# A change to a kernel

A Trainium2 kernel in Tile. Each change is traced through the code before it is run; then its result is given, and at the end why.

## The inputs

From the reference program:

~~~python
D_MODEL = 1024
BATCH = 1
SEQ = 1024
DEPTH = 1
DEC_BATCH = 8
DEC_SEQ = 1
PAST_LEN = 1024
PAGE_SIZE = 128
H_RET = 4
DK_RET = D_MODEL // 8
DV_RET = D_MODEL // 8
RET_WIDTH = H_RET * DV_RET
H_DIFF = 4
DH_DIFF = D_MODEL // 16
DV_DIFF = 2 * DH_DIFF
DIFF_WIDTH = H_DIFF * DV_DIFF
MIX_WIDTH = RET_WIDTH + DIFF_WIDTH
IN_SPLITS = (H_RET * DK_RET, H_RET * DK_RET, H_RET * DV_RET, RET_WIDTH,
             H_DIFF * 2 * DH_DIFF, H_DIFF * 2 * DH_DIFF, H_DIFF * DV_DIFF)
IN_WIDTH = sum(IN_SPLITS)
D_FF = ((8 * D_MODEL // 3 + 127) // 128) * 128
CONV_W = 3
RET_CHUNK = 128
Q_BLOCK = 128
EPS = 1e-6
NEG_INF = -1e30
kernel_name = "hybrid_retention_diffattn_convffn_step"
_drawn_inputs = setup_inputs
def setup_inputs(seed: int = 0) -> dict:
    key = jax.random.key(seed)
    ks = jax.random.split(key, 24)
    f32 = jnp.float32
    n_pages = PAST_LEN // PAGE_SIZE
    n_pool = (5 * DEC_BATCH * n_pages + 3) // 4
    nrm = lambda k, shape, s: jax.random.normal(k, shape, f32) * s
    perm = jax.random.permutation(ks[0], n_pool)[:DEC_BATCH * n_pages]
    return {
        'x_prompt': nrm(ks[1], (BATCH, SEQ, D_MODEL), 1.0),
        'x_sample': nrm(ks[2], (DEC_BATCH, DEC_SEQ, D_MODEL), 1.0),
        'state_ret': nrm(ks[3], (DEPTH, DEC_BATCH, H_RET, DK_RET, DV_RET), 0.5),
        'cache_k': nrm(ks[4], (DEPTH, n_pool, PAGE_SIZE, H_DIFF, 2, DH_DIFF), 1.0),
        'cache_v': nrm(ks[5], (DEPTH, n_pool, PAGE_SIZE, H_DIFF, DV_DIFF), 1.0),
        'state_conv': nrm(ks[6], (DEPTH, DEC_BATCH, CONV_W - 1, D_FF), 1.0),
        'page_table': perm.reshape(DEC_BATCH, n_pages).astype(jnp.int32),
        'norm_mix_pre': 1.0 + nrm(ks[7], (DEPTH, D_MODEL), 0.02),
        'norm_mix_post': 1.0 + nrm(ks[8], (DEPTH, D_MODEL), 0.02),
        'w_in': nrm(ks[9], (DEPTH, D_MODEL, IN_WIDTH), D_MODEL ** -0.5),
        'w_o': nrm(ks[10], (DEPTH, MIX_WIDTH, D_MODEL), MIX_WIDTH ** -0.5),
        'lambda_q1': nrm(ks[11], (DEPTH, DH_DIFF), 0.1),
        'lambda_k1': nrm(ks[12], (DEPTH, DH_DIFF), 0.1),
        'lambda_q2': nrm(ks[13], (DEPTH, DH_DIFF), 0.1),
        'lambda_k2': nrm(ks[14], (DEPTH, DH_DIFF), 0.1),
        'subln_g': 1.0 + nrm(ks[15], (DEPTH, DV_DIFF), 0.02),
        'norm_ffn_pre': 1.0 + nrm(ks[16], (DEPTH, D_MODEL), 0.02),
        'norm_ffn_post': 1.0 + nrm(ks[17], (DEPTH, D_MODEL), 0.02),
        'w_ffn_in': nrm(ks[18], (DEPTH, D_MODEL, 2 * D_FF), D_MODEL ** -0.5),
        'conv_w': nrm(ks[19], (DEPTH, CONV_W, D_FF), CONV_W ** -0.5),
        'conv_b': nrm(ks[20], (DEPTH, D_FF), 0.01),
        'w_ffn_out': nrm(ks[21], (DEPTH, D_FF, D_MODEL), D_FF ** -0.5),
    }
def setup_inputs(seed=0):
    import zlib
    import numpy as np
    out = dict(_drawn_inputs(seed))
    spreads = {}
    factors = {'norm_mix_post': 3.628,
     'subln_g': 4.24,
     'norm_ffn_pre': 2.974,
     'norm_ffn_post': 4.963,
     'conv_b': 8.0}
    for name, (base, spread) in spreads.items():
        noise = np.random.default_rng([zlib.crc32(name.encode()), seed]).standard_normal(out[name].shape)
        drawn = base * np.exp(spread * noise) if base else spread * noise
        out[name] = __import__('jax').numpy.asarray(drawn.astype(out[name].dtype))
    for name, factor in factors.items():
        out[name] = (out[name] * factor).astype(out[name].dtype)
    return out
~~~

## The kernel

This version passes the check below. Parts that the changes do not touch are left out, as marked.

~~~python
import math
from contextlib import ExitStack
import concourse.bass as bass
import concourse.tile as tile
from concourse import mybir
from concourse.bass import ds
from concourse._compat import with_exitstack
F32 = mybir.dt.float32
F32R = mybir.dt.float32r
I32 = mybir.dt.int32
AF = mybir.ActivationFunctionType
ALU = mybir.AluOpType
AX = mybir.AxisListType
PS = bass.MemoryType.PSUM
DR = bass.MemoryType.DRAM
P = 128
D = 1024
T = 1024
NS = 8
TT = T + NS
SEG = TT // 3
YN = 256
YS = (TT - YN) // 2
ND = D // P
DFF = 2816
NF = DFF // P
H = 4
NPAGE = 8
NPOOL = 80
EPS = 1e-6
LAM0 = 0.8 - 0.6 * math.exp(0.0)
RSC = 128.0 ** -0.5
C_ID, C_ONE, C_KD, C_EV, C_OD, C_M8, C_SEL, C_M2, C_NH = 0, 128, 256, 260, 261, 262, 270, 302, 430
C_W = 438
def col_blocks(n):
    return [(c, min(P, n - c)) for c in range(0, n, P)]
D_RATE, R_RATE, K_PACE, V_PACE = 1.42, 0.88, 3.0, 2.35
PG_BUFS, AHEAD, TAIL = 4, 2, 2
V_AHEAD, V_POOL = 3, (1,)
WARM = 11
@with_exitstack
def step_kernel(ctx: ExitStack, tc: tile.TileContext, gam, g128, xT, w_in, w_o, w_f, w_y, norms, ngb, cst, subln,
# ... lines 43 to 45 left out
    def opened(name, side="left"):
        cm = tc.tile_pool(name=name, bufs=1, side=side, reuse_waits="tile")
        return cm, cm.__enter__()
    def closed(*cms):
        for cm in cms:
            cm.__exit__(None, None, None)
    c_cm, cp = opened("consts")
    w_cm, wp = opened("weights")
    sp_cm, sp = opened("segs", "right")
    dp = ctx.enter_context(tc.tile_pool(name="spill", bufs=1, space=DR))
    qa = ctx.enter_context(tc.tile_pool(name="banks", bufs=1, space=PS))
    NB = {"mm": 2, "S": 3, "t": 2, "o": 1}
    def bank(tag, name):
        return qa.tile([P, 512], F32, tag=tag, bufs=NB[tag], name=name)
    def bank4(tag, name):
        return bank(tag, name).rearrange("p (a b) -> p a b", b=P)
    gn = cp.tile([P, 4, ND], F32, name="gn")
    nc.scalar.dma_start(gn, norms)
    ct = cp.tile([P, C_W], F32, name="ct")
    nc.scalar.dma_start(ct, cst)
    ident = ct[:, C_ID:C_ID + P]
    ones = ct[:, C_ONE:C_ONE + P]
    nh = ct[:, C_NH:C_NH + 8]
    ones_r = cp.tile([P, P], F32R, name="ones_r")
    nc.vector.tensor_copy(ones_r, ones)
    x1d = dp.tile([P, ND, TT], F32, name="x1d")
    md = [dp.tile([P, TT], F32, name=f"md{i}") for i in range(8)]
    warm = cp.tile([P, 1], F32, name="warm")
# ... lines 74 to 76 left out
    def load_w(src):
        raw = wp.tile([P, ND, P], F32, tag="wraw", bufs=2, name="wraw")
        raw_dmas.append(nc.sync.dma_start(raw, src).ins)
        return raw
    def split_w(raw, pl=None, tag="", parts=1, bufs=2):
        pl = pl or wp
        hi = pl.tile([P, ND, P], F32R, tag="wh" + tag, bufs=bufs, name="wh")
        lo = pl.tile([P, ND, P], F32R, tag="wl" + tag, bufs=bufs, name="wl")
        for i in range(parts):
            k = slice(i * ND // parts, (i + 1) * ND // parts)
            nc.scalar.activation(hi[:, k], raw[:, k], AF.Copy)
            nc.vector.tensor_tensor(lo[:, k], raw[:, k], hi[:, k].bitcast(F32), ALU.subtract)
        return hi, lo
    def prod3(ps, wh, wl, ah, al, order, n0, n1, first=True, last=True):
        for i, k in enumerate(order):
            nc.tensor.matmul(ps, lhsT=wh[:, k, :], rhs=ah[:, k, n0:n1], start=(first and i == 0), stop=False)
            nc.tensor.matmul(ps, lhsT=wh[:, k, :], rhs=al[:, k, n0:n1], start=False, stop=False)
            nc.tensor.matmul(ps, lhsT=wl[:, k, :], rhs=ah[:, k, n0:n1], start=False,
                             stop=(last and i == len(order) - 1))
    def rstd_1(pl, acc):
        n = acc.shape[1]
        blks = col_blocks(n)
        nb = len(blks)
        n1 = bank("t", "n1")[:, 0:nb]
        nc.vector.memset(n1[:, nb - 1:nb], 0.0)
        for b, (c, w) in enumerate(blks):
            nc.tensor.matmul(n1[0:w, b:b + 1], lhsT=acc[:, c:c + w], rhs=ones[:, 0:1], start=True, stop=True)
        ms = pl.tile([P, nb], F32, tag="ms", bufs=2, name="ms")
        nc.vector.tensor_scalar(ms, n1, 1.0 / D, EPS, ALU.mult, ALU.add)
        rr = pl.tile([P, nb], F32, tag="rr", bufs=2, name="rr")
        nc.gpsimd.tensor_tensor(rr, ms, nh[:, 0:nb], ALU.pow)
        rs = pl.tile([P, 2, nb], F32R, tag="rs", bufs=2, name="rs")
        nc.vector.tensor_copy(rs[:, 0, :], rr)
        nc.vector.tensor_tensor(rs[:, 1, :], rr, rs[:, 0, :].bitcast(F32), ALU.subtract)
        dg = pl.tile([P, 2, n], F32R, tag="dg", bufs=1, name="dg")
        for b, (c, w) in enumerate(blks):
            for i in range(2):
                nc.vector.tensor_scalar(dg[:, i, c:c + w], ident[:, 0:w], rs[:, i, b:b + 1].bitcast(F32), None,
                                        ALU.mult)
        return dg
    def rstd_2(dg):
        n = dg.shape[2]
        bc = bank("t", "bc")[:, 0:n]
        for i in range(2):
            nc.tensor.matmul(bc, lhsT=ones_r, rhs=dg[:, i, :], start=(i == 0), stop=(i == 1))
        return bc
    def new_acc(pl, bufs=1, n=SEG):
        return pl.tile([P, n], F32, tag="acc", bufs=bufs, name="acc")
    def add_sq(pl, acc, src, first, eng, dve=False, bufs=3):
        if first:
            nc.scalar.activation(acc, src, AF.Square)
        else:
            sq = pl.tile([P, acc.shape[1]], F32, tag="sq", bufs=bufs, name="sq")
            if dve:
                nc.vector.tensor_tensor(sq, src, src, ALU.mult)
            else:
                nc.scalar.activation(sq, src, AF.Square)
            eng.tensor_tensor(acc, acc, sq, ALU.add)
    pa_cm, pa = opened("pa")
    px_cm, px = opened("px")
    wz = px.tile([P, 512], mybir.dt.bfloat16, name="wz")
    nc.vector.memset(wz, 0.0)
    wps = bank("t", "wps")
    for _ in range(WARM):
        nc.tensor.matmul(wps, lhsT=wz[:, 0:P], rhs=wz, start=True, stop=True)
    def aux(shape=None, name="aux", dt=F32):
        return pb.tile(shape or [P, TT], dt, tag="aux", bufs=8, name=name)
    rbc = pa.tile([P, TT], F32, name="rbc")
    raws = [wp.tile([P, ND, P], F32, tag="wraw", bufs=2, name="wraw") for _ in range(2)]
    raws.append(px.tile([P, ND, P], F32, name="wraw"))
    xraw = [px.tile([P, ND, SEG], F32, name=f"xraw{s}") for s in range(3)]
# ... lines 148 to 157 left out
    zs = pa.tile([P, 28, NS], F32, name="zs")
    nc.gpsimd.memset(zs, 0.0)
    xhl, accs = [], []
    def prep_x(s):
        a = sp.tile([P, ND, SEG + 2], F32R, tag="seg", bufs=6, name="xh")
        b = sp.tile([P, ND, SEG + 2], F32R, tag="seg", bufs=6, name="xl")
        for k in range(ND):
            nc.scalar.activation(a[:, k, 0:SEG], xraw[s][:, k, :], AF.Identity, scale=gn[:, 0, k:k + 1])
            nc.vector.scalar_tensor_tensor(b[:, k, 0:SEG], xraw[s][:, k, :], gn[:, 0, k:k + 1],
                                           a[:, k, 0:SEG].bitcast(F32), ALU.mult, ALU.subtract)
        xhl.append((a, b))
    def squares_x(s):
        acc = new_acc(px)
        for k in range(ND):
            add_sq(px, acc, xraw[s][:, k, :], k == 0, nc.gpsimd, dve=(k % 4 == 3))
        return acc
    def x_rstd(s, dg):
        bc = rstd_2(dg)
        nc.vector.tensor_copy(rbc[:, s * SEG:(s + 1) * SEG], bc)
    Z = {}
    seen = set()
    def z_unit(e, s, w, ps):
        prod3(ps, *w, *xhl[s], range(ND), 0, SEG)
    def z_evac(e, s, ps):
        scale = 0.125 if 16 <= e < 20 else (RSC if 4 <= e < 8 else 1.0)
        if e not in Z:
            Z[e] = pa.tile([P, TT], F32, tag="zT", bufs=8, name="z")
        seen.add((e, s))
        z = Z[e]
        sl = slice(s * SEG, (s + 1) * SEG)
        nc.vector.scalar_tensor_tensor(z[:, sl], ps, scale, rbc[:, sl], ALU.mult, ALU.mult)
        if 12 <= e < 16:
            nc.scalar.activation(z[:, sl], z[:, sl], AF.Silu)
        if s == 2:
            nc.gpsimd.tensor_copy(zs[:, e, :], z[:, T:TT])
            if 20 <= e < 24:
                nc.scalar.dma_start(kT[e - 20], z)
            if 24 <= e < 28:
                nc.scalar.dma_start(vT[e - 24], z)
# ... lines 197 to 199 left out
    for s in range(3):
# ... lines 201 to 204 left out
        if s == 0:
            for k in range(ND):
                for i in range(2):
                    prod3(units[i][2], *w3[i], *xhl[0], [k], 0, SEG, first=(k == 0), last=(k == ND - 1))
            z_unit(head[2], 0, w3[2], units[2][2])
            dg = rstd_1(px, squares_x(0))
        else:
            for i, (e, _, ps) in enumerate(units):
                z_unit(e, s, w3[i], ps)
                if i == 1:
                    x_rstd(s - 1, dg)
                    for p in pend:
                        z_evac(*p)
                    pend = []
            if s == 1:
                dg = rstd_1(px, squares_x(1))
        pend += units
    w_next = split_w(load_w(w_in[17]))
    raw_next = load_w(w_in[21])
    def x_last(dg):
        x_rstd(2, dg)
        for p in pend:
            z_evac(*p)
    LATE = {}
    def tail_a():
        nonlocal pb, pd, pk, msd, nlam, lcol, gs
        pb_cm, pb = opened("pb")
        pd_cm, pd = opened("pd")
        LATE["pk"], pk = opened("pk", "right")
        LATE.update(pb=pb_cm, pd=pd_cm)
        msd = pb.tile([P, 4, NS], F32, name="msd")
        lam_t = aux([P, 4, 64], name="lam_t")
        nc.scalar.dma_start(lam_t, lams)
        lsc = aux([P, 64], name="lsc")
        ld = pa.tile([P, 2], F32, name="ld")
        for i in range(2):
            nc.vector.tensor_tensor_reduce(lsc, lam_t[:, 2 * i, :], lam_t[:, 2 * i + 1, :], 1.0, 0.0,
                                           ALU.mult, ALU.add, ld[:, i:i + 1])
        le = pa.tile([P, 2], F32, name="le")
        nc.scalar.activation(le, ld, AF.Exp)
        nlam = pa.tile([P, 1], F32, name="nlam")
        nc.vector.scalar_tensor_tensor(nlam, le[:, 1:2], LAM0, le[:, 0:1], ALU.subtract, ALU.subtract)
        lcol = pa.tile([P, 1], F32, name="lcol")
        nc.vector.scalar_tensor_tensor(lcol, ct[:, C_OD:C_OD + 1], nlam, ct[:, C_EV:C_EV + 1],
                                       ALU.mult, ALU.add)
        gs = pa.tile([P, 1], F32, name="gs")
        nc.scalar.dma_start(gs, subln)
    pb = pd = pk = msd = nlam = lcol = gs = None
    def m_out(name):
        return pb.tile([P, TT], F32, tag="mt", bufs=1, name=name)
    def transpose4(src, evac):
        tp = bank4("t", "tp")
        for i, a in enumerate(src):
            nc.tensor.transpose(tp[:, i, :], a, ident)
        evac(tp[:, 0:len(src), :])
    def blocks(z, g):
        return [z[:, (4 * g + i) * P:(4 * g + i + 1) * P] for i in range(4)]
    def sub_norm(on, n, c=1.0):
        ss = pa.tile([P, n], F32, tag="ss", bufs=2, name="ss")
        for i in range(n):
            sq = pb.tile([P, P], F32, tag="sqn", bufs=2, name="sqn")
            nc.scalar.activation(sq, on[:, i, :], AF.Square, accum_out=ss[:, i:i + 1])
        nc.vector.tensor_scalar(ss, ss, 1.0 / (c * c * P), EPS / (c * c), ALU.mult, ALU.add)
        rr = pa.tile([P, n], F32, tag="rrn", bufs=2, name="rrn")
        nc.gpsimd.tensor_tensor(rr, ss, nh[:, 0:n], ALU.pow)
        nc.vector.tensor_tensor(on, on, rr.unsqueeze(2).broadcast_to([P, n, P]), ALU.mult)
    def diff_head(h):
        zq, zk, zv = Z.pop(16 + h), Z.pop(20 + h), Z.pop(24 + h)
        bias = aux([P, 1024], name="bias")
        nc.sync.dma_start(bias, alibi[h])
        lo_h, hi_h = slice(0, 64), slice(64, 128)
        ks = [pd.tile([P, 1024], F32R, name=f"ks{m}", tag=f"ks{m}") for m in range(2)]
        qs = [pd.tile([P, 1024], F32R, name=f"qs{m}", tag=f"qs{m}") for m in range(2)]
        kl = pd.tile([P, 1024], F32R, name="kl", tag="kl")
        ql = aux([P, 1024], name="ql", dt=F32R)
        nc.scalar.activation(qs[0], zq[:, 0:T], AF.Copy)
        nc.scalar.activation(ks[0], zk[:, 0:T], AF.Copy)
        nc.vector.tensor_tensor(ql, zq[:, 0:T], qs[0].bitcast(F32), ALU.subtract)
        nc.vector.tensor_tensor(kl, zk[:, 0:T], ks[0].bitcast(F32), ALU.subtract)
        nc.sync.dma_start(ks[1][lo_h].bitcast(F32), ks[0][hi_h].bitcast(F32))
        nc.sync.dma_start(ks[1][hi_h].bitcast(F32), ks[0][hi_h].bitcast(F32))
        nc.sync.dma_start(qs[1][hi_h].bitcast(F32), qs[0][hi_h].bitcast(F32))
        nc.sync.dma_start(qs[1][lo_h].bitcast(F32), ql[hi_h].bitcast(F32))
        nc.sync.dma_start(ks[0][hi_h].bitcast(F32), ks[0][lo_h].bitcast(F32))
        nc.sync.dma_start(qs[0][hi_h].bitcast(F32), ql[lo_h].bitcast(F32))
        vn = zv[:, 0:T].rearrange("p (a b) -> p a b", b=P)
        for g in range(2):
            transpose4(blocks(zv, g), lambda tp: nc.scalar.activation(vn[:, 4 * g:4 * g + 4, :], tp, AF.Copy))
        yield
        A = {}
        R0 = {}
        OP = {}
        def score(i, m, n0, w, pt, mn):
            r = slice(64 * m, 64 * m + 64)
            n1 = min(w, n0 + 512)
            sps = bank("S", "sps")[:, 0:n1 - n0]
            q = slice(i * P, (i + 1) * P)
            nc.tensor.matmul(sps, lhsT=qs[m][:, q], rhs=ks[m][:, n0:n1], start=True, stop=False)
            nc.tensor.matmul(sps, lhsT=qs[m][r, q], rhs=kl[r, n0:n1], start=False, stop=True)
            mo = pa.tile([P, 1], F32, tag="mn", bufs=6, name="mn")
            nc.vector.tensor_tensor_reduce(pt[:, n0:n1], sps, bias[:, 1024 - w + n0:1024 - w + n1],
                                           -1.0, mn, ALU.add, ALU.min, mo)
            return mo
        def tr(i):
            p0, p1 = A[i]
            for j0 in range(0, i + 1, 4):
                nj = min(4, i + 1 - j0)
                transpose4([p0[:, (j0 + j) * P:(j0 + j + 1) * P] for j in range(nj)],
                           lambda tp: nc.scalar.activation(
                               p1[:, j0 * P:(j0 + nj) * P].rearrange("p (a b) -> p a b", b=P), tp, AF.Copy))
        def av_mm(i):
            g, il = divmod(i, 4)
            if il == 0:
                OP[g] = bank4("o", "ops")
            _, at = A.pop(i)
            for j in range(i + 1):
                nc.tensor.matmul(OP[g][:, il, :], lhsT=at[:, j * P:(j + 1) * P], rhs=vn[:, j, :],
                                 start=(j == 0), stop=(j == i))
        def post1(g):
            on = pb.tile([P, 4, P], F32, tag="on", bufs=1, name="on")
            nc.vector.tensor_tensor(on, OP.pop(g), R0[g].unsqueeze(2).broadcast_to([P, 4, P]), ALU.mult)
            sub_norm(on, 4, 1.0 - LAM0)
            return on
        def post2(g, on):
            transpose4([on[:, i, :] for i in range(4)],
                       lambda tp: nc.scalar.activation(
                           mt[:, 512 * g:512 * g + 512].rearrange("p (a b) -> p a b", b=P), tp,
                           AF.Identity, scale=gs))
        on0 = None
        mt = m_out("mtd")
        for i in range(8):
            w = (i + 1) * P
            if i > 1:
                tr(i - 2)
            if i % 4 == 0:
                R0[i // 4] = pa.tile([P, 4], F32, tag="r0", bufs=2, name="r0")
            sm = pa.tile([P, 2], F32, tag="sm", bufs=4, name="sm")
            pm_ = []
            for m in range(2):
                pt = aux([P, 1024], name="pt")
                mn = score(i, m, 0, w, pt, 3e38)
                if m == 1 and i > 1:
                    av_mm(i - 2)
                    if i == 5:
                        on0 = post1(0)
                if w > 512:
                    mn = score(i, m, 512, w, pt, mn)
                nc.scalar.activation(pt[:, 0:w], pt[:, 0:w], AF.Exp, bias=mn, scale=-1.0,
                                     accum_out=sm[:, m:m + 1])
                pm_.append(pt)
            p0, p1 = pm_
            rs = pa.tile([P, 2], F32, tag="rs", bufs=4, name="rs")
            nc.vector.reciprocal(rs, sm)
            nc.vector.tensor_copy(R0[i // 4][:, i % 4:i % 4 + 1], rs[:, 0:1])
            cf = pa.tile([P, 1], F32, tag="cf", bufs=4, name="cf")
            nc.vector.scalar_tensor_tensor(cf, sm[:, 0:1], nlam, rs[:, 1:2], ALU.mult, ALU.mult)
            nc.vector.scalar_tensor_tensor(p0[:, 0:w], p1[:, 0:w], cf, p0[:, 0:w], ALU.mult, ALU.add)
            A[i] = (p0, p1)
            yield
            if i == 6:
                post2(0, on0)
        tr(6)
        av_mm(6)
        yield
        tr(7)
        av_mm(7)
        on1 = post1(1)
        yield
        yield
        post2(1, on1)
        nc.sync.dma_start(md[4 + h][:, 0:T], mt[:, 0:T])
        yield
    PR = {}
    def pr_tile(shape, name, dt=F32, **kw):
        return PR["pool"].tile(shape, dt, name=name, **kw)
    def sample_attention():
        ptt = pk.tile([1, NS * NPAGE], I32, name="ptt")
# ... lines 382 to 385 left out
        q8 = pk.tile([NS, 512], F32, tag="qb", bufs=2, name="q8")
        nc.scalar.activation(q8, q_ps[0:NS, :], AF.Copy)
        q8d = dp.tile([NS, 512], F32, name="q8d")
        nc.sync.dma_start(q8d, q8)
        sc = pk.tile([P, NPAGE, H, 32], F32, tag="sc", name="sc")
        nc.gpsimd.memset(sc, 0.0)
        pz = pk.tile([P, H, 32], F32, tag="s5", bufs=3, name="pz")
        nc.gpsimd.memset(pz, 0.0)
        vd = pk.tile([P, H, 32], F32, tag="s5", bufs=3, name="vd")
        nc.gpsimd.memset(vd, 0.0)
        ez = pk.tile([P, 40], F32, name="ez")
# ... lines 397 to 399 left out
        def page(i):
            src = kpool if i < NS * NPAGE else vpool
            i %= NS * NPAGE
            with ExitStack() as es:
                if not page_dmas:
                    es.enter_context(tc.issue_after(raw_dmas[6]))
                if len(page_dmas) >= 8:
                    es.enter_context(tc.issue_after(page_dmas[-8]))
                reg = nc.sync.value_load(ptt[0:1, i:i + 1], min_val=0, max_val=NPOOL - 1)
            pg = pk.tile([P, H, P], F32, name="pg", tag="pg", bufs=PG_BUFS)
            page_dmas.append(nc.sync.dma_start(pg, src[ds(reg, 1)].rearrange("a p h e -> (a p) h e")).ins)
            return pg
        def qrow(b):
            qb = pk.tile([P, 512], F32, tag="qb", bufs=2, name="qb")
            nc.sync.dma_start(qb, q8d[b:b + 1, :].broadcast_to([P, 512]))
            return qb
# ... lines 416 to 418 left out
        def get(ahead):
            while len(pages) < ahead + 1 and todo:
                pages.append(page(todo.pop(0)))
            return pages.pop(0)
        yield
        q_next = qrow(0)
        held = None
        def reduce_page(kp, b, p):
            nc.vector.tensor_reduce(sc[:, p, :, 2 * b:2 * b + 2], kp.rearrange("p h (m e) -> p h m e", m=2),
                                    AX.X, ALU.add)
# ... lines 429 to 445 left out
        ps = sc.rearrange("p a h c -> p (a h c)")
        mna = 3e38
        for g in range(2):
# ... lines 449 to 451 left out
            bis = pk.tile([P, 512], F32, tag="qb", bufs=2, name="bis")
            nc.sync.dma_start(bis, alibi_s[:, 512 * g:512 * g + 512])
            mo = pa.tile([P, 1], F32, tag="mn", bufs=6, name="mna")
# ... lines 455 to 461 left out
        sv = pk.tile([P, 8], F32, name="sv")
# ... lines 463 to 465 left out
        nc.scalar.activation(ps, ps, AF.Exp, bias=mns, scale=-1.0, accum_out=sma)
        nc.scalar.activation(pnw, snb, AF.Exp, bias=mns, scale=1.0)
# ... lines 468 to 471 left out
        selc = pk.tile([P, 32], F32, name="selc")
        nc.vector.tensor_scalar(selc, ct[:, C_SEL:C_SEL + 32], cfs, None, ALU.mult)
        dx = pk.tile([P, 128], F32, tag="s5", bufs=3, name="dx")
# ... lines 475 to 482 left out
        at = pk.tile([P, NPAGE, NS, H], F32, name="at")
# ... lines 484 to 487 left out
        vx = pk.tile([P, P], F32, tag="s5", bufs=3, name="vx")
# ... lines 489 to 491 left out
        on_s = pk.tile([P, 1, P], F32, tag="s5", bufs=3, name="on_s")
# ... lines 493 to 507 left out
        for b0 in range(0, NS, 2):
            accs_v = [pk.tile([P, H, P], F32, tag="qb", bufs=2, name="acc_v") for _ in range(2)]
# ... lines 510 to 539 left out
    def ret_head(h):
        zq, zk, zv = Z.pop(h), Z.pop(4 + h), Z.pop(8 + h)
# ... lines 542 to 548 left out
        for g in range(2):
            aps = bank4("S", "aps")
            for i in range(4):
                c = slice((4 * g + i) * P, (4 * g + i + 1) * P)
                nc.tensor.matmul(aps[:, i, :], lhsT=zk[:, c], rhs=zq[:, c], start=True, stop=True)
            nc.vector.tensor_tensor(att[:, 4 * g:4 * g + 4, :], aps, rd[:, 0:1, :].broadcast_to([P, 4, P]),
                                    ALU.mult)
        for g in range(2):
            transpose4(blocks(zv, g), lambda tp: nc.scalar.activation(vn[:, 4 * g:4 * g + 4, :], tp, AF.Copy))
        yield
        for g in range(2):
            transpose4(blocks(zk, g), lambda tp: nc.scalar.activation(
                kn[:, 4 * g:4 * g + 4, :], tp, AF.Identity, scale=ct[:, C_KD + h:C_KD + h + 1]))
        nc.gpsimd.tensor_tensor(qd, qd, rd[:, 1:2, :].broadcast_to([P, 8, P]), ALU.mult)
        yield
        st = aux([P, 8, P], name="st")
        for g in range(2):
# ... lines 566 to 569 left out
            for i in range(4):
# ... lines 571 to 573 left out
                else:
                    nc.vector.scalar_tensor_tensor(st[:, c, :], st[:, c - 1, :], g128[h], kvp[:, i, :],
                                                   ALU.mult, ALU.add)
        nc.scalar.dma_start(rsp[h], st[:, 7, :])
        qs, ks, vs = zs[:, h, :], zs[:, 4 + h, :], zs[:, 8 + h, :]
        q8 = PR["q8"]
        for j in range(2):
# ... lines 581 to 613 left out
        on = att
# ... lines 615 to 652 left out
    def sides():
        for h in range(H):
            while not all((e, 2) in seen for e in (16 + h, 20 + h, 24 + h)):
                yield
            yield from diff_head(h)
        closed(LATE["pd"])
        PR["cm"], PR["pool"] = opened("pr")
        PR["q8"] = pr_tile([P, NS, 32], "q8")
        nc.gpsimd.memset(PR["q8"], 0.0)
        for h in range(H):
            while not all((e, 2) in seen for e in (h, 4 + h, 8 + h)):
                yield
            yield from ret_head(h)
    def stage_m(s, ks):
        n = SEG if s < 2 or ks[0] < 4 else SEG - NS
        ms = PR["pool"].tile([P, 4, SEG], F32, tag="ms", bufs=2, name="ms")
        for i, k in enumerate(ks):
            nc.sync.dma_start(ms[:, i, 0:n], md[k][:, s * SEG:s * SEG + n])
        return ms
    side = sides()
    credit = pages_due = 0.0
    blocks_left = [17, 21, 25, 18, 19, 22, 26, 23, 27] + \
        [e for h in range(H) for e in (4 + h, h, 8 + h, 12 + h)]
    done = 3
    for n, e in enumerate(blocks_left):
# ... lines 678 to 683 left out
        for s in range(3):
            ps = bank(("mm", "mm", "S" if "pool" in PR else "mm")[s], "ps_in")[:, 0:SEG]
            z_unit(e, s, w, ps)
            if n == 0 and s == 0:
                dg = rstd_1(px, squares_x(2))
            if n == 0 and s == 1:
                x_last(dg)
                closed(px_cm)
                tail_a()
            z_evac(e, s, ps)
            if done >= 4:
                credit += D_RATE if e >= 16 else R_RATE
                while credit >= 1.0:
                    next(side, None)
                    credit -= 1.0
            if e == 19 and s == 2:
                PR["pager"] = sample_attention()
            if "pager" in PR:
                pages_due += V_PACE if "v" in PR else K_PACE
                while pages_due >= 1:
                    pages_due -= 1
                    if next(PR["pager"], 0) == 0:
                        del PR["pager"]
                        break
        done += 1
    order = [4, 5, 6, 7, 0, 1, 2, 3]
    mhl = [[sp.tile([P, ND, SEG + 2], F32R, tag="seg", bufs=6, name=n) for n in ("mh", "ml")] for _ in range(3)]
    def split_m(s, src, k0, nk, c0=0, n=SEG):
        a, b = mhl[s]
        o = (slice(None), slice(k0, k0 + nk), slice(c0, c0 + n))
        nc.scalar.activation(a[o], src, AF.Copy)
        nc.vector.tensor_tensor(b[o], src, a[o].bitcast(F32), ALU.subtract)
    def split_last(s):
        split_m(s, PR["last"][:, s * SEG:(s + 1) * SEG].unsqueeze(1), 3, 1)
    first = {}
# ... lines 719 to 750 left out
    def norms_stage(s, acc, mix):
        yield
        dg = rstd_1(pw, acc)
        yield
        yield
        bc = rstd_2(dg)
        x1 = pw.tile([P, ND, SEG], F32, tag="x1", name="x1")
# ... lines 758 to 768 left out
        yield
        dg = rstd_1(pw, acc2)
        yield
        yield
        bc = rstd_2(dg)
        a = sp.tile([P, ND, SEG + 2], F32R, tag="seg", bufs=6, name="hh")
        b = sp.tile([P, ND, SEG + 2], F32R, tag="seg", bufs=6, name="hl")
        if s == 0:
            zt = pw.tile([P, ND, 2], F32, name="zt")
# ... lines 778 to 783 left out
        for d in range(ND):
            t = pw.tile([P, SEG], F32, tag="sq", bufs=3, name="ht")
# ... lines 786 to 796 left out
    for s in range(3):
        mh, ml = mhl[s]
        acc = new_acc(pw, 2)
        mix = []
        for d in range(ND):
# ... lines 802 to 811 left out
            mx = pw.tile([P, SEG], F32, tag="mix", bufs=8, name="mix")
# ... lines 813 to 822 left out
    cwt = ft.tile([P, NF, 3], F32, name="cwt")
    nc.scalar.dma_start(cwt, cw)
    cbt = ft.tile([P, NF], F32, name="cbt")
    nc.scalar.dma_start(cbt, cb)
    sct = ft.tile([P, NF, NS, 2], F32, name="sct")
    nc.scalar.dma_start(sct, sconv)
    gsm = ft.tile([P, NF, NS], F32, name="gsm")
    usm = ft.tile([P, NF, NS], F32, name="usm")
    cpt = ft.tile([P, NF, 2], F32, name="cpt")
    def bank_f(name):
        nonlocal rot
        rot += 1
        return bank(("mm", "S", "S", "mm", "S", "o")[rot % 6], name)
    def ffn_in(j, s, wg, wu):
# ... lines 837 to 842 left out
        c = ft.tile([P, SEG], F32, tag="c", bufs=3, name="c")
# ... lines 844 to 854 left out
    def wpair(j):
        where = (ft, "2") if j % 2 else (None, "")
        return split_w(load_w(w_f[j]), *where), split_w(load_w(w_f[NF + j]), *where)
    def ffn_samples():
        sc1 = ft.tile([P, NF, NS], F32, name="sc1")
        sc2 = ft.tile([P, NF, NS], F32, name="sc2")
# ... lines 861 to 875 left out
    a01 = f1.tile([P, NF, 2 * SEG], F32, name="a01")
# ... lines 877 to 883 left out
    for _ in chain:
# ... lines 885 to 887 left out
    a2 = f2.tile([P, NF, SEG], F32, name="a2")
    av.append(a2)
    for _ in ffn_in(0, 2, *wj[0]):
        pass
    w_next = wpair(2)
    for _ in ffn_in(1, 2, *wj[1]):
# ... lines 894 to 904 left out
    py_cm, py = opened("py", "right")
    def finish(part, acc, fv, x1):
        dg = rstd_1(py, acc)
        yield
        bc = rstd_2(dg)
        bs = py.tile([P, YS], F32, tag="bs", name="bs")
        nc.scalar.activation(bs, bc, AF.Copy)
        yield
        for d in range(ND):
            nc.vector.tensor_tensor(fv[:, d, :], fv[:, d, :], bs, ALU.mult)
            nc.gpsimd.tensor_tensor(x1[:, d, :], x1[:, d, :], fv[:, d, :], ALU.add)
            nc.sync.dma_start(yT[part, :, d, :], x1[:, d, :])
            yield
    def split_y(raw, pl=None, bufs=2):
        pl = pl or wp
        wh = pl.tile([P, 2, 512], F32R, tag="wh", bufs=bufs, name="wyh")
        wl = pl.tile([P, 2, 512], F32R, tag="wl", bufs=bufs, name="wyl")
        nc.scalar.activation(wh, raw, AF.Copy)
        nc.vector.tensor_tensor(wl, raw, wh.bitcast(F32), ALU.subtract)
        return wh, wl
    def split_a(n, srcs):
        ah = py.tile([P, n], F32R, tag="ah", bufs=4, name="ah")
        al = py.tile([P, n], F32R, tag="al", bufs=4, name="al")
        c = 0
        for src in srcs:
            o = slice(c, c + src.shape[1])
            c += src.shape[1]
            nc.scalar.activation(ah[:, o], src, AF.Copy)
            nc.vector.tensor_tensor(al[:, o], src, ah[:, o].bitcast(F32), ALU.subtract)
        return ah, al
    def load_t(part, g, f):
        raw = wp.tile([P, 2, 512], F32, tag="wraw", bufs=2, name="wyraw")
        nc.sync.dma_start(raw, w_y[g, f // 2])
        src = lambda i: ([a01[:, i, 0:YS]] if part == 0 else [a01[:, i, YS:2 * SEG], a2[:, i, YN:SEG]])
        return (*split_y(raw), [split_a(YS, src(f + i)) for i in range(2)])
    def load_n(f):
        pl, bufs = (py, 1) if f % 3 == 1 else (wp, 2)
        raw = pl.tile([P, 2, 512], F32, tag="wraw", bufs=bufs, name="wyraw")
        nc.sync.dma_start(raw, w_y[:, f // 2, :, f % 2].rearrange("g p c -> p g c"))
        return (*split_y(raw, pl, bufs), split_a(YN, [a2[:, f, 0:YN]]))
    loads = iter([(load_t, (p, g, f)) for p in range(2) for g in range(2) for f in range(0, NF, 2)]
                 + [(load_n, (f,)) for f in range(NF)])
    def load_next():
        f, args = next(loads, (None, None))
        return f(*args) if f else None
    chain = None
    y_next = load_next()
    for part in range(2):
        x1 = py.tile([P, ND, YS], F32, tag="x1", bufs=2, name="x1y")
# ... lines 954 to 958 left out
        fv = py.tile([P, ND, YS], F32, tag="fv", bufs=2, name="fv")
        acc = new_acc(py, 2, YS)
        for g in range(2):
            pss = [bank(t, "ps_y")[:, 0:YS] for t in (("S", "S", "mm", "mm"), ("S", "o", "t", "mm"))[g]]
            def step(f, i, d, wh, wl, ah, al):
                w = slice(d * P, d * P + P)
                nc.tensor.matmul(pss[d], lhsT=wh[:, i, w], rhs=ah, start=(f == 0), stop=False)
                nc.tensor.matmul(pss[d], lhsT=wh[:, i, w], rhs=al, start=False, stop=False)
                nc.tensor.matmul(pss[d], lhsT=wl[:, i, w], rhs=ah, start=False, stop=(f == NF - 1))
# ... lines 968 to 990 left out
    gb = py.tile([P, D], F32, name="gb")
    nc.sync.dma_start(gb, ngb)
    xt = py.tile([P, ND, YN], F32, tag="x1", bufs=2, name="xt")
    nc.sync.dma_start(xt, x1d[:, :, 2 * SEG:2 * SEG + YN])
    xn = py.tile([P, 2, D], F32, tag="x1", bufs=2, name="xn")
    fn = py.tile([P, 2, D], F32, tag="fv", bufs=2, name="fn")
    sn = py.tile([P, 2, 4], F32, name="sn")
    psn = [[bank(t, "ps_n") for t in ts] for ts in (("S", "S"), ("mm", "o"))]
    def step_n(f, b, c, wh, wl, ah, al):
        t = slice(b * P, b * P + P)
        nc.tensor.matmul(psn[b][c], lhsT=ah[:, t], rhs=wh[:, c], start=(f == 0), stop=False)
        nc.tensor.matmul(psn[b][c], lhsT=ah[:, t], rhs=wl[:, c], start=False, stop=False)
        nc.tensor.matmul(psn[b][c], lhsT=al[:, t], rhs=wh[:, c], start=False, stop=(f == NF - 1))
# ... lines 1004 to 1006 left out
        wh, wl, a = y_next.pop(0)
# ... lines 1008 to 1020 left out
    for _ in chain:
        pass
    for b in range(2):
        for c in range(2):
# ... lines 1025 to 1027 left out
            sq = py.tile([P, 512], F32, tag="sq", bufs=2, name="sqy")
# ... lines 1029 to 1051 left out
    hh, bb, mm = r // 32, (r % 32) // 2, r % 2
# ... lines 1053 to 1080 left out
def kernel(**inputs):
# ... lines 1082 to 1089 left out
    def cols(v):
        return v.reshape(-1, P).T
    def blk(w):
        kk, n = w.shape
        return w.reshape(kk // P, P, n // P, P).transpose(2, 1, 0, 3)
# ... lines 1095 to 1120 left out
    for n, v in ins.items():
        v = np.ascontiguousarray(v)
        arrays["in_" + n] = v
        args.append(nc.dram_tensor("in_" + n, v.shape, _mybir.dt.from_np(v.dtype), kind="ExternalInput").ap())
    for n, shape in outs.items():
        args.append(nc.dram_tensor("out_" + n, shape, _mybir.dt.float32, kind="ExternalOutput").ap())
# ... lines 1127 to 1142 left out
~~~

## The check

Each version is built for the chip and then run in the instruction-level simulator with its race detector on. The run must end, and the outputs must be finite and agree with the reference within bounds. A version can fail by a data race, a semaphore race, a deadlock, NaN or inf, wrong values, a read of memory that it has not written, or a refusal by the build. The simulator fills memory that was never written with NaN and refuses most reads of bytes that still belong to an earlier tile. Tile gives a tile its slot at its first write; tiles of one tag take their slots in the order in which the code first writes them, while other ready work may be reordered; a deadlock over slots is found when the kernel is built.

## Change 1, to the kernel above

~~~diff
--- before.py
+++ after.py
@@ -34,7 +34,7 @@
 C_W = 438
 def col_blocks(n):
     return [(c, min(P, n - c)) for c in range(0, n, P)]
-D_RATE, R_RATE, K_PACE, V_PACE = 1.42, 0.88, 3.0, 2.35
+D_RATE, E_RATE, R_RATE, K_PACE, V_PACE = 1.55, 0.85, 0.5, 1.1, 0.85
 PG_BUFS, AHEAD, TAIL = 4, 2, 2
 V_AHEAD, V_POOL = 3, (1,)
 WARM = 11
@@ -108,12 +108,11 @@
         rs = pl.tile([P, 2, nb], F32R, tag="rs", bufs=2, name="rs")
         nc.vector.tensor_copy(rs[:, 0, :], rr)
         nc.vector.tensor_tensor(rs[:, 1, :], rr, rs[:, 0, :].bitcast(F32), ALU.subtract)
-        dg = pl.tile([P, 2, n], F32R, tag="dg", bufs=1, name="dg")
-        for b, (c, w) in enumerate(blks):
-            for i in range(2):
-                nc.vector.tensor_scalar(dg[:, i, c:c + w], ident[:, 0:w], rs[:, i, b:b + 1].bitcast(F32), None,
-                                        ALU.mult)
-        return dg
+        dg = pl.tile([P, 2 * nb, P], F32R, tag="dg", bufs=1, name="dg")
+        nc.vector.tensor_tensor(dg, ident.unsqueeze(1).broadcast_to([P, 2 * nb, P]),
+                                rs.bitcast(F32).rearrange("p a b -> p (a b)").unsqueeze(2)
+                                .broadcast_to([P, 2 * nb, P]), ALU.mult)
+        return dg.rearrange("p (a b) c -> p a (b c)", a=2)[:, :, 0:n]
     def rstd_2(dg):
         n = dg.shape[2]
         bc = bank("t", "bc")[:, 0:n]
@@ -132,6 +131,8 @@
             else:
                 nc.scalar.activation(sq, src, AF.Square)
             eng.tensor_tensor(acc, acc, sq, ALU.add)
+    fixed = tc.manual_schedule(engines={mybir.EngineType.PE})
+    fixed.__enter__()
     pa_cm, pa = opened("pa")
     px_cm, px = opened("px")
     wz = px.tile([P, 512], mybir.dt.bfloat16, name="wz")
@@ -207,17 +208,18 @@
                 for i in range(2):
                     prod3(units[i][2], *w3[i], *xhl[0], [k], 0, SEG, first=(k == 0), last=(k == ND - 1))
             z_unit(head[2], 0, w3[2], units[2][2])
-            dg = rstd_1(px, squares_x(0))
+            acc = squares_x(0)
         else:
             for i, (e, _, ps) in enumerate(units):
                 z_unit(e, s, w3[i], ps)
+                if i == 0:
+                    dg = rstd_1(px, acc)
                 if i == 1:
                     x_rstd(s - 1, dg)
                     for p in pend:
                         z_evac(*p)
                     pend = []
-            if s == 1:
-                dg = rstd_1(px, squares_x(1))
+            acc = squares_x(s)
         pend += units
     w_next = split_w(load_w(w_in[17]))
     raw_next = load_w(w_in[21])
@@ -268,43 +270,58 @@
         rr = pa.tile([P, n], F32, tag="rrn", bufs=2, name="rrn")
         nc.gpsimd.tensor_tensor(rr, ss, nh[:, 0:n], ALU.pow)
         nc.vector.tensor_tensor(on, on, rr.unsqueeze(2).broadcast_to([P, n, P]), ALU.mult)
-    def diff_head(h):
-        zq, zk, zv = Z.pop(16 + h), Z.pop(20 + h), Z.pop(24 + h)
+    ready = {}
+    def diff_prep(h):
+        zq, zk = Z.pop(16 + h), Z.pop(20 + h)
         bias = aux([P, 1024], name="bias")
         nc.sync.dma_start(bias, alibi[h])
         lo_h, hi_h = slice(0, 64), slice(64, 128)
         ks = [pd.tile([P, 1024], F32R, name=f"ks{m}", tag=f"ks{m}") for m in range(2)]
         qs = [pd.tile([P, 1024], F32R, name=f"qs{m}", tag=f"qs{m}") for m in range(2)]
-        kl = pd.tile([P, 1024], F32R, name="kl", tag="kl")
-        ql = aux([P, 1024], name="ql", dt=F32R)
+        kl = [pd.tile([P, 1024], F32R, name="kl0", tag="kl"), aux([P, 1024], name="kl1", dt=F32R)]
+        ql = zq[:, 0:T].bitcast(F32R)
+        nc.scalar.activation(ks[0], zk[:, 0:T], AF.Copy)
         nc.scalar.activation(qs[0], zq[:, 0:T], AF.Copy)
-        nc.scalar.activation(ks[0], zk[:, 0:T], AF.Copy)
+        nc.vector.tensor_tensor(kl[0], zk[:, 0:T], ks[0].bitcast(F32), ALU.subtract)
         nc.vector.tensor_tensor(ql, zq[:, 0:T], qs[0].bitcast(F32), ALU.subtract)
-        nc.vector.tensor_tensor(kl, zk[:, 0:T], ks[0].bitcast(F32), ALU.subtract)
         nc.sync.dma_start(ks[1][lo_h].bitcast(F32), ks[0][hi_h].bitcast(F32))
         nc.sync.dma_start(ks[1][hi_h].bitcast(F32), ks[0][hi_h].bitcast(F32))
         nc.sync.dma_start(qs[1][hi_h].bitcast(F32), qs[0][hi_h].bitcast(F32))
+        nc.sync.dma_start(kl[1][lo_h].bitcast(F32), kl[0][hi_h].bitcast(F32))
+        nc.sync.dma_start(kl[1][hi_h].bitcast(F32), kl[0][hi_h].bitcast(F32))
         nc.sync.dma_start(qs[1][lo_h].bitcast(F32), ql[hi_h].bitcast(F32))
         nc.sync.dma_start(ks[0][hi_h].bitcast(F32), ks[0][lo_h].bitcast(F32))
+        nc.sync.dma_start(kl[0][hi_h].bitcast(F32), kl[0][lo_h].bitcast(F32))
         nc.sync.dma_start(qs[0][hi_h].bitcast(F32), ql[lo_h].bitcast(F32))
+        ready[h] = (ks, qs, kl, bias)
+    def have(*es):
+        return all((e, 2) in seen for e in es)
+    def diff_head(h):
+        if h not in ready:
+            diff_prep(h)
+            yield
+        ks, qs, kl, bias = ready.pop(h)
+        zv = Z.pop(24 + h)
         vn = zv[:, 0:T].rearrange("p (a b) -> p a b", b=P)
         for g in range(2):
             transpose4(blocks(zv, g), lambda tp: nc.scalar.activation(vn[:, 4 * g:4 * g + 4, :], tp, AF.Copy))
-        yield
+            yield
         A = {}
         R0 = {}
         OP = {}
-        def score(i, m, n0, w, pt, mn):
-            r = slice(64 * m, 64 * m + 64)
-            n1 = min(w, n0 + 512)
-            sps = bank("S", "sps")[:, 0:n1 - n0]
-            q = slice(i * P, (i + 1) * P)
-            nc.tensor.matmul(sps, lhsT=qs[m][:, q], rhs=ks[m][:, n0:n1], start=True, stop=False)
-            nc.tensor.matmul(sps, lhsT=qs[m][r, q], rhs=kl[r, n0:n1], start=False, stop=True)
-            mo = pa.tile([P, 1], F32, tag="mn", bufs=6, name="mn")
-            nc.vector.tensor_tensor_reduce(pt[:, n0:n1], sps, bias[:, 1024 - w + n0:1024 - w + n1],
-                                           -1.0, mn, ALU.add, ALU.min, mo)
-            return mo
+        def score(i, m, w, pt):
+            mn = 3e38
+            for n0 in range(0, w, 512):
+                n1 = min(w, n0 + 512)
+                sps = bank("S", "sps")[:, 0:n1 - n0]
+                q = slice(i * P, (i + 1) * P)
+                nc.tensor.matmul(sps, lhsT=qs[m][:, q], rhs=ks[m][:, n0:n1], start=True, stop=False)
+                nc.tensor.matmul(sps, lhsT=qs[m][:, q], rhs=kl[m][:, n0:n1], start=False, stop=True)
+                mo = pa.tile([P, 1], F32, tag="mn", bufs=6, name="mn")
+                nc.vector.tensor_tensor_reduce(pt[:, n0:n1], sps, bias[:, 1024 - w + n0:1024 - w + n1],
+                                               -1.0, mn, ALU.add, ALU.min, mo)
+                mn = mo
+            return mn
         def tr(i):
             p0, p1 = A[i]
             for j0 in range(0, i + 1, 4):
@@ -330,48 +347,48 @@
                        lambda tp: nc.scalar.activation(
                            mt[:, 512 * g:512 * g + 512].rearrange("p (a b) -> p a b", b=P), tp,
                            AF.Identity, scale=gs))
-        on0 = None
+        on = None
         mt = m_out("mtd")
-        for i in range(8):
+        for i in range(10):
             w = (i + 1) * P
-            if i > 1:
-                tr(i - 2)
-            if i % 4 == 0:
-                R0[i // 4] = pa.tile([P, 4], F32, tag="r0", bufs=2, name="r0")
-            sm = pa.tile([P, 2], F32, tag="sm", bufs=4, name="sm")
-            pm_ = []
+            if i < 8:
+                if i % 4 == 0:
+                    R0[i // 4] = pa.tile([P, 4], F32, tag="r0", bufs=2, name="r0")
+                sm = pa.tile([P, 2], F32, tag="sm", bufs=4, name="sm")
+                pm_ = []
             for m in range(2):
-                pt = aux([P, 1024], name="pt")
-                mn = score(i, m, 0, w, pt, 3e38)
-                if m == 1 and i > 1:
+                if i < 8:
+                    pt = aux([P, 1024], name="pt")
+                    mn = score(i, m, w, pt)
+                    nc.scalar.activation(pt[:, 0:w], pt[:, 0:w], AF.Exp, bias=mn, scale=-1.0,
+                                         accum_out=sm[:, m:m + 1])
+                    pm_.append(pt)
+                    yield
+                if i > 1 and m == 0:
+                    tr(i - 2)
+                    yield
+                if i > 1 and m == 1:
                     av_mm(i - 2)
                     if i == 5:
-                        on0 = post1(0)
-                if w > 512:
-                    mn = score(i, m, 512, w, pt, mn)
-                nc.scalar.activation(pt[:, 0:w], pt[:, 0:w], AF.Exp, bias=mn, scale=-1.0,
-                                     accum_out=sm[:, m:m + 1])
-                pm_.append(pt)
-            p0, p1 = pm_
-            rs = pa.tile([P, 2], F32, tag="rs", bufs=4, name="rs")
-            nc.vector.reciprocal(rs, sm)
-            nc.vector.tensor_copy(R0[i // 4][:, i % 4:i % 4 + 1], rs[:, 0:1])
-            cf = pa.tile([P, 1], F32, tag="cf", bufs=4, name="cf")
-            nc.vector.scalar_tensor_tensor(cf, sm[:, 0:1], nlam, rs[:, 1:2], ALU.mult, ALU.mult)
-            nc.vector.scalar_tensor_tensor(p0[:, 0:w], p1[:, 0:w], cf, p0[:, 0:w], ALU.mult, ALU.add)
-            A[i] = (p0, p1)
-            yield
-            if i == 6:
-                post2(0, on0)
-        tr(6)
-        av_mm(6)
-        yield
-        tr(7)
-        av_mm(7)
-        on1 = post1(1)
-        yield
-        yield
-        post2(1, on1)
+                        on = post1(0)
+                    yield
+            if i == 7:
+                post2(0, on)
+                if h < H - 1 and have(17 + h, 21 + h):
+                    diff_prep(h + 1)
+            if i < 8:
+                p0, p1 = pm_
+                rs = pa.tile([P, 2], F32, tag="rs", bufs=4, name="rs")
+                nc.vector.reciprocal(rs, sm)
+                nc.vector.tensor_copy(R0[i // 4][:, i % 4:i % 4 + 1], rs[:, 0:1])
+                cf = pa.tile([P, 1], F32, tag="cf", bufs=4, name="cf")
+                nc.vector.scalar_tensor_tensor(cf, sm[:, 0:1], nlam, rs[:, 1:2], ALU.mult, ALU.mult)
+                nc.vector.scalar_tensor_tensor(p0[:, 0:w], p1[:, 0:w], cf, p0[:, 0:w], ALU.mult, ALU.add)
+                A[i] = (p0, p1)
+        on = post1(1)
+        for _ in range(4):
+            yield
+        post2(1, on)
         nc.sync.dma_start(md[4 + h][:, 0:T], mt[:, 0:T])
         yield
     PR = {}
@@ -553,12 +570,14 @@
                 nc.tensor.matmul(aps[:, i, :], lhsT=zk[:, c], rhs=zq[:, c], start=True, stop=True)
             nc.vector.tensor_tensor(att[:, 4 * g:4 * g + 4, :], aps, rd[:, 0:1, :].broadcast_to([P, 4, P]),
                                     ALU.mult)
+            yield
         for g in range(2):
             transpose4(blocks(zv, g), lambda tp: nc.scalar.activation(vn[:, 4 * g:4 * g + 4, :], tp, AF.Copy))
-        yield
+            yield
         for g in range(2):
             transpose4(blocks(zk, g), lambda tp: nc.scalar.activation(
                 kn[:, 4 * g:4 * g + 4, :], tp, AF.Identity, scale=ct[:, C_KD + h:C_KD + h + 1]))
+            yield
         nc.gpsimd.tensor_tensor(qd, qd, rd[:, 1:2, :].broadcast_to([P, 8, P]), ALU.mult)
         yield
         st = aux([P, 8, P], name="st")
@@ -574,6 +593,7 @@
                 else:
                     nc.vector.scalar_tensor_tensor(st[:, c, :], st[:, c - 1, :], g128[h], kvp[:, i, :],
                                                    ALU.mult, ALU.add)
+            yield
         nc.scalar.dma_start(rsp[h], st[:, 7, :])
         qs, ks, vs = zs[:, h, :], zs[:, 4 + h, :], zs[:, 8 + h, :]
         q8 = PR["q8"]
@@ -652,7 +672,8 @@
         yield
     def sides():
         for h in range(H):
-            while not all((e, 2) in seen for e in (16 + h, 20 + h, 24 + h)):
+            while not have(16 + h, 20 + h, 24 + h):
+                idle.append(h)
                 yield
             yield from diff_head(h)
         closed(LATE["pd"])
@@ -660,7 +681,8 @@
         PR["q8"] = pr_tile([P, NS, 32], "q8")
         nc.gpsimd.memset(PR["q8"], 0.0)
         for h in range(H):
-            while not all((e, 2) in seen for e in (h, 4 + h, 8 + h)):
+            while not have(h, 4 + h, 8 + h):
+                idle.append(4 + h)
                 yield
             yield from ret_head(h)
     def stage_m(s, ks):
@@ -669,9 +691,23 @@
         for i, k in enumerate(ks):
             nc.sync.dma_start(ms[:, i, 0:n], md[k][:, s * SEG:s * SEG + n])
         return ms
+    idle = []
     side = sides()
     credit = pages_due = 0.0
-    blocks_left = [17, 21, 25, 18, 19, 22, 26, 23, 27] + \
+    def tick(e):
+        nonlocal credit, pages_due
+        credit += D_RATE if e >= 16 else (E_RATE if "pool" not in PR else R_RATE)
+        while credit >= 1.0:
+            next(side, None)
+            credit -= 1.0
+        if "pager" in PR:
+            pages_due += V_PACE if "v" in PR else K_PACE
+            while pages_due >= 1:
+                pages_due -= 1
+                if next(PR["pager"], 0) == 0:
+                    del PR["pager"]
+                    break
+    blocks_left = [17, 21, 25, 18, 22, 26, 19, 23, 27] + \
         [e for h in range(H) for e in (4 + h, h, 8 + h, 12 + h)]
     done = 3
     for n, e in enumerate(blocks_left):
@@ -683,30 +719,22 @@
             early = stage_m(0, [4, 5, 6, 7])
         for s in range(3):
             ps = bank(("mm", "mm", "S" if "pool" in PR else "mm")[s], "ps_in")[:, 0:SEG]
-            z_unit(e, s, w, ps)
+            for ks in ((0, 1, 2), (3, 4, 5), (6, 7)):
+                prod3(ps, *w, *xhl[s], ks, 0, SEG, first=(ks[0] == 0), last=(ks[-1] == ND - 1))
+                if n or s == 2:
+                    tick(e)
             if n == 0 and s == 0:
-                dg = rstd_1(px, squares_x(2))
+                dg = rstd_1(px, acc)
             if n == 0 and s == 1:
                 x_last(dg)
                 closed(px_cm)
                 tail_a()
             z_evac(e, s, ps)
-            if done >= 4:
-                credit += D_RATE if e >= 16 else R_RATE
-                while credit >= 1.0:
-                    next(side, None)
-                    credit -= 1.0
             if e == 19 and s == 2:
                 PR["pager"] = sample_attention()
-            if "pager" in PR:
-                pages_due += V_PACE if "v" in PR else K_PACE
-                while pages_due >= 1:
-                    pages_due -= 1
-                    if next(PR["pager"], 0) == 0:
-                        del PR["pager"]
-                        break
         done += 1
     order = [4, 5, 6, 7, 0, 1, 2, 3]
+    closed(fixed)
     mhl = [[sp.tile([P, ND, SEG + 2], F32R, tag="seg", bufs=6, name=n) for n in ("mh", "ml")] for _ in range(3)]
     def split_m(s, src, k0, nk, c0=0, n=SEG):
         a, b = mhl[s]
@@ -753,6 +781,7 @@
         dg = rstd_1(pw, acc)
         yield
         yield
+        yield
         bc = rstd_2(dg)
         x1 = pw.tile([P, ND, SEG], F32, tag="x1", name="x1")
         nc.sync.dma_start(x1, xT[s])
@@ -768,6 +797,7 @@
         yield
         yield
         dg = rstd_1(pw, acc2)
+        yield
         yield
         yield
         bc = rstd_2(dg)
@@ -904,7 +934,9 @@
     closed(ft_cm, sp_cm)
     py_cm, py = opened("py", "right")
     def finish(part, acc, fv, x1):
+        yield
         dg = rstd_1(py, acc)
+        yield
         yield
         bc = rstd_2(dg)
         bs = py.tile([P, YS], F32, tag="bs", name="bs")
@@ -913,7 +945,7 @@
         for d in range(ND):
             nc.vector.tensor_tensor(fv[:, d, :], fv[:, d, :], bs, ALU.mult)
             nc.gpsimd.tensor_tensor(x1[:, d, :], x1[:, d, :], fv[:, d, :], ALU.add)
-            nc.sync.dma_start(yT[part, :, d, :], x1[:, d, :])
+            nc.gpsimd.dma_start(yT[part, :, d, :], x1[:, d, :])
             yield
     def split_y(raw, pl=None, bufs=2):
         pl = pl or wp
~~~

### Trace

1. The diff, hunk by hunk.
   - Rates: `E_RATE` is new; the rates now count per third of a unit.
   - `rstd_1`: one broadcast multiply fills `dg`, now [P, 2*nb, P].
   - `tc.manual_schedule(engines={PE})` opens before `pa` and closes after the block loop, so PE keeps code order there.
   - Head phase: `squares_x` and `rstd_1` are separated through `acc`.
   - `diff_prep`: `ql` lies in `zq`, and `kl` has two tiles, one in tag `aux`.
   - `diff_head`: finer yields, and `diff_prep(h + 1)` at i == 7.
   - `ret_head`: more yields. `tick` runs inside `z_unit`'s product. The block order moves 19 behind 26.
   - `norms_stage` and `finish`: extra yields; `yT` stores move to gpsimd.

2. `dg` values. For n = 344, nb = 3: `rs` flattens as a*3+b, and `"p (a b) c -> p a (b c)"` with a=2 undoes it. Element (a, b, c) is ident[p,c]*rs[p,a,b], as the loop gave. The last block has w = 88; columns 344 to 383 are written and sliced off. Partitions 88 to 127 of the last n1 column come from `nc.vector.memset(n1[:, nb - 1:nb], 0.0)`, so the power sees EPS and 0 times a finite number is 0. Both inputs and the output are SBUF. Values match.

3. `dg` space. It grows by 320 B at n = 344, and by 992 B at n = 388 (4096 against 3104). The late phase from printed tiles: a01 60544, a2 30272, wp 24576, constants about 2450. In py: x1 and fv 49664, acc 3104, ah and al 12416, gb 4096, the f % 3 set 12288, dg 4096, bs 1552, sq 4096, small ones about 250. The sum is about 209400 B against about 208 KiB (224 less 16 KiB in the Trainium skill's SBUF page). Left-out lines may hold more tiles, so the total is not complete; the printed part fits.

4. `acc` chain with bufs=1. At s=1, i=0, `rstd_1(px, acc)` reads the sum of s=0, and `acc = squares_x(1)` follows. At s=2 the same with s=1's sum; at n=0, s=0 the sum of s=2 is read, and `x_last(dg)` comes after unit (17,1). Every `dg` is read by `x_rstd` before the next one is made. Order holds.

5. Can PE's code order stall on head banks? The tags of `units` are in left-out lines. The printed order needs two units of s+1 to have banks while three of s wait for evacuation, five banks of mm, S and o (six). `n1` and `bc` use the two t banks, and DVE frees them. Nothing printed collides; the tags stay unseen.

6. `diff_prep` data. m=0: qs0 holds q-high over q-low, ks0 the key twice, kl0 its residual twice. m=1: qs1 low half from `ql[hi_h]`, high half from `qs[0][hi_h]`; ks1 and kl1 hold the second half-key and residual in both halves. So `lhsT=qs[m][:, q]` with `kl[m]` adds q-high*kl plus q-low*kl: a small extra correction term, toward the exact product. The copies out of `kl[0][hi_h]` and `qs[0][hi_h]` are written before the DMAs that overwrite those halves, and Tile tracks those overlaps. Correct.

7. Does `ql` inside `zq` destroy data still wanted? It writes columns 0:T after `qs[0]` is copied from them; the subtraction is element by element in place. The sample columns T:TT are outside, and `zs` took them already in `z_evac`. Blocks 16 to 19 have no `kT` or `vT` store. Closed.

8. `aux` slots (8). At step i: bias, kl1, two tiles each of i-2, i-1, i: 2+6 = 8. Tile (3,0) needs a slot of A[0], and `av_mm(0)` stands in i=2, before it in PE order. At i=7 `av_mm(5)` precedes `diff_prep(h + 1)`: live are A[6], pair 7, bias, kl1 (6), plus the two new = 8. The next head's first `pt` follows `av_mm(7)`. Exactly full, never over. `lam_t` and `lsc` end in `tail_a`.

9. `ks`, `qs`, `kl` have one slot each. `diff_prep(h + 1)` comes after both `score(7, m, ...)` calls, so all readers precede the overwriters. `on` for post2(0) is read at i=7 before `post1(1)`. At i = 8 and 9 only tr and av of 6 and 7 run; A[7] is set in i=7. Fine.

10. Steps against blocks. Head 0 has 40 yields, ready heads 39. Ticks: 3 at n=0, then 9 a block, 13.95 steps each. Cumulative: 4, 18, 32, 46, 60, 74, 88, 102, 116. Prep of head 1 falls at step 32 with 17 and 21 seen; of head 2 at 71 (22 seen at 60); of head 3 at 110 (23 seen at 102). Head 1 starts at 41, head 2 at 80, head 3 at 119, each with its values seen.

11. `zT` slots (8) under fixed PE. Can a unit's evacuation wait on a slot whose last reader is later on PE? The ninth tile is 26, first written in n=5 after step 60; 16, 20, 24, 17, 21 are released by about step 36. Far from full. Around the retention blocks: 27, 4, 0, 8, 12, 5, 1, 9 are eight; 27 is released by `av_mm(7)` at step 152, during block 5. Retention head 0 starts at step 158, tick 50 of 144.

12. Continuing: live then are 4, 0, 8, 12, 5, 1, 9, 13, and tile 6 is the ninth. Between tick 50 and unit (6,0)'s evacuation at tick 75 about 12 retention steps run. The printed part of `ret_head` finishes both `st` groups after about nine yields; `zk`'s last printed use lies in or before these. A slot is therefore free unless the left-out lines keep all four tiles. Even then, PE has (6,1) and (6,2) before `mm` blocks. Likely closed.

13. Interleaved `tick`. `prod3` over (0,1,2), (3,4,5), (6,7) starts only at k=0 and stops only at 7. Side work between uses other bank tiles, so its start flag, which by the PSUM page clears bits for a whole 2 KiB bank, never touches the open group. With S for s=2, two S slots remain for side work.

14. Pager. It starts after 19's last evacuation, with q of 16 to 19 in `zs`. Keys 23 and 27 are evacuated in the next two blocks, about 20 pager steps; the key pages alone take 64, and `snb` is used after them. `raw_dmas[6]` is older than before, so it exists.

15. Extra yields in `norms_stage` and `finish`: the printed `for _ in chain` drains remain; the intermediate stepping is left out. `yT` stores on gpsimd read x1 after its add; Tile adds that wait, and SBUF to DRAM is legal there. `idle` and `have` exist before `side` first runs.

16. Weighed: no certain fault. The riskiest new access is a `zT` or `aux` slot under fixed PE order; `_, at = A.pop(i)` in `av_mm`, placed before each new pair, closes the `aux` side, and step counts close `zT`. What remains is unseen bank tags and the space left in py. The forecast is a pass.

Verdict before the run: it passes the check (chance of passing: 73 in 100).

### Result

The version passed the check.

## Why change 1 passed

A near version deadlocked:

~~~text
DeadlockException: Deadlock detected!
Tile wh_4824 (needed by I-4826, InstActivation from kernel.py::88) is waiting for a slot of tag 'wh' (without tag= or offset=, a tile's tag is its name) of pool 'weights' (bufs=2); all of that tag's slots are held by wh_4357, wh_4571.
Tile z_4649 (needed by I-4650, InstTensorScalarPtr from kernel.py::188) is waiting for a slot of tag 'zT' of pool 'pa' (bufs=8); all of that tag's slots are held by z_2645, z_2975, z_3239, z_3521, z_3768, z_3975, z_4204, z_4433.
Tile ps_in_4735 (needed by I-4736, InstMatmult from kernel.py::93) is waiting for a slot of tag 'mm' of pool 'banks' (bufs=2); all of that tag's slots are held by ps_in_4577, ps_in_4652.
[cut]
~~~

From that version to this one:

~~~diff
--- before.py
+++ after.py
@@ -35,5 +35,5 @@
 def col_blocks(n):
     return [(c, min(P, n - c)) for c in range(0, n, P)]
-D_RATE, R_RATE, K_PACE, V_PACE = 1.35, 0.6, 1.0, 0.78
+D_RATE, E_RATE, R_RATE, K_PACE, V_PACE = 1.55, 0.85, 0.5, 1.1, 0.85
 PG_BUFS, AHEAD, TAIL = 4, 2, 2
 V_AHEAD, V_POOL = 3, (1,)
@@ -50,5 +50,4 @@
         for cm in cms:
             cm.__exit__(None, None, None)
-    ctx.enter_context(tc.manual_schedule(engines={mybir.EngineType.PE}))
     c_cm, cp = opened("consts")
     w_cm, wp = opened("weights")
@@ -133,4 +132,6 @@
                 nc.scalar.activation(sq, src, AF.Square)
             eng.tensor_tensor(acc, acc, sq, ALU.add)
+    fixed = tc.manual_schedule(engines={mybir.EngineType.PE})
+    fixed.__enter__()
     pa_cm, pa = opened("pa")
     px_cm, px = opened("px")
@@ -696,5 +697,5 @@
     def tick(e):
         nonlocal credit, pages_due
-        credit += D_RATE if e >= 16 else R_RATE
+        credit += D_RATE if e >= 16 else (E_RATE if "pool" not in PR else R_RATE)
         while credit >= 1.0:
             next(side, None)
@@ -707,5 +708,5 @@
                     del PR["pager"]
                     break
-    blocks_left = [17, 21, 25, 18, 19, 22, 26, 23, 27] + \
+    blocks_left = [17, 21, 25, 18, 22, 26, 19, 23, 27] + \
         [e for h in range(H) for e in (4 + h, h, 8 + h, 12 + h)]
     done = 3
@@ -734,4 +735,5 @@
         done += 1
     order = [4, 5, 6, 7, 0, 1, 2, 3]
+    closed(fixed)
     mhl = [[sp.tile([P, ND, SEG + 2], F32R, tag="seg", bufs=6, name=n) for n in ("mh", "ml")] for _ in range(3)]
     def split_m(s, src, k0, nk, c0=0, n=SEG):
~~~

The tightest place is tag `zT`: eight slots, with PE held to code order. A ninth `z` can be evacuated only if an earlier `z` can be freed without PE work that stands behind the matmul at which the banks run out. Around the first retention blocks, 27, 4, 0, 8, 12, 5, 1, 9 fill the slots; block 13 is the ninth.

Tile 27 is freed by diff head 3's `av_mm(7)`, side step 152 of 157.

- Passing rates: 75 ticks at 1.55 give 116.25. Step 152 then comes at about the 43rd tick at `E_RATE` 0.85, in block 5. Block 13's first evacuation follows tick 66.
- Near rates: 75 at 1.35 give 101.25, plus 66 at 0.6 makes about 141. `av_mm(7)` is still unissued.

This fits the near message: `z_4649` waits on eight held slots, so its product keeps `ps_in_4577`. `ps_in_4652` follows, and `ps_in_4735` wants a third `mm` bank. `"S" if "pool" in PR else "mm"` picks `mm`, so the diff heads had not finished. PE stops there, ahead of `av_mm(7)`.

The message does not name the blocks; matching `z_4649` to block 13 is by count, so likely. The rule comes from the message and the code: slot waits under a fixed PE order. `blocks_left` was also reordered, the pager's paces were raised, and the fixed PE order now ends after the block loop; the separate effects of these were not run.

On a chip. No chip run of this version is shown, and a pass in the simulator leaves that open.

The trace in hindsight. The forecast was right. Steps 11 and 12 decided it, with step 10's counts: eight `zT` holders, 27 released at step 152 during block 5, before block 13's evacuation. Recounted: 116.25 + 43 × 0.85 is about 152.8, and the pool opens at tick 50. No step's conclusion is false, but step 14 calls 27 a key block, while `vT[e - 24]` shows that it holds values. The left-out lines of `ret_head` bear on step 12, the unseen bank tags on step 5, the partly unseen space total on step 3, and the pager's 64 key pages in step 14. The result settles those doubts for the build and simulator. The trace did not name the rate constants as the guard, though its step counts rest on them.

To carry over. When a change fixes PE's code order and paces side work by rates, count side steps up to each ninth tile of an eight-slot tag: the last PE reader of an old tile must be issued before the new tile's banks run out.
